# A change to a kernel

A Trainium2 kernel in raw Bass. Each change is traced through the code before it is run; then its result is given, and at the end why.

## The inputs

From the reference program:

~~~python
D_MODEL = 1024
BATCH = 1
SEQ = 256
DEPTH = 2
CHUNK = 64
N_MIXERS = 2
N_LAYERS_A = (DEPTH + N_MIXERS - 1) // N_MIXERS
N_LAYERS_B = DEPTH // N_MIXERS
CONV_A_WIDTH = 31
CONV_B_WIDTH = 3
N_GROUPS = 4
EXPERTS_PER_GROUP = 8
N_EXPERTS = N_GROUPS * EXPERTS_PER_GROUP
TOP_K = 2
D_EXPERT = D_MODEL // 2
ROUTE_BLOCK = 128
ALPHA = (2.0 * DEPTH) ** 0.25
BETA = (8.0 * DEPTH) ** -0.25
LN_EPS = 1e-5
HEAD_DIM = 64
ROPE_THETA = 10000.0
A_HEADS = 8
A_CONFIGS = ((128, 1), (512, 4), (2048, 16))
B_HEADS = 8
B_KV_HEADS = 2
B_WINDOW = 128
C_HEADS = 8
IDX_HEADS = 8
IDX_DIM = 64
TOPK_MAX = 256
QUERY_BLOCK = 128
BAND_BLOCK = 128
D_FF = 2816
DN_ALPHA = (2 * DEPTH) ** 0.25
DN_BETA = (8 * DEPTH) ** -0.25
A_W = A_HEADS * HEAD_DIM
B_QW = B_HEADS * HEAD_DIM
B_KW = B_KV_HEADS * HEAD_DIM
C_W = C_HEADS * HEAD_DIM
D_IN = sum(IN_SIZES)
_drawn_inputs = setup_inputs
def setup_inputs(seed=0):
    out = dict(first_inputs(seed))
    for name, value in second_inputs(seed + 1).items():
        if name != "x":
            out[name + "_2"] = value
    return out
def setup_inputs(seed=0):
    import zlib
    import numpy as np
    out = dict(_drawn_inputs(seed))
    spreads = {}
    factors = {'a_b_in': 6.142,
     'a_b_dw': 4.054,
     'a_ln_g': 15.743,
     'a_ln_b': 15.8,
     'a_b_out': 8.837,
     'r_b_group': 11.284,
     'r_b_expert': 7.376,
     'sink_b_2': 23.839,
     'mix_ln_b': 2.694,
     'ffn_ln_g': 2.783,
     'ffn_ln_b': 2.968}
    for name, (base, spread) in spreads.items():
        noise = np.random.default_rng([zlib.crc32(name.encode()), seed]).standard_normal(out[name].shape)
        drawn = base * np.exp(spread * noise) if base else spread * noise
        out[name] = __import__('jax').numpy.asarray(drawn.astype(out[name].dtype))
    for name, factor in factors.items():
        out[name] = (out[name] * factor).astype(out[name].dtype)
    return out
~~~

## The kernel

This version passes the check below. Parts that the changes do not touch are left out, as marked.

~~~python
from collections import namedtuple
from contextlib import ExitStack
import numpy as np
import concourse.bass as bass
from concourse import mybir
F32 = mybir.dt.float32
F32R = mybir.dt.float32r
U32 = mybir.dt.uint32
I32 = mybir.dt.int32
ALU = mybir.AluOpType
ACT = mybir.ActivationFunctionType
AX = mybir.AxisListType.X
P = 128
T = 256
D = 1024
KC = 8
E = 32
# ... lines 18 to 20 left out
ALPHA = (2.0 * DEPTH) ** 0.25
EPS = 1e-5
NEG = -1e30
# ... lines 24 to 26 left out
NSLOT = 8
# ... lines 28 to 38 left out
C_ID, C_INV, C_SAME, C_MA, C_MB, C_MC, C_IO, C_IG, C_TRI, C_I5 = 0, 128, 129, 161, 545, 929, 1313, 1345, 1377, 1505
NFIRST = 161
NCONST = 2017
NVAL = 200
CAP = 64
# ... lines 44 to 120 left out
        self.make, self.sems, self.value, self.count, self.owner, self.blank, self.now = make, {}, {}, {}, {}, True, None
    def mark(self, name, *label, by=1):
        if name not in self.sems:
            self.sems[name] = self.make(name)
        assert self.owner.setdefault(name, self.now) == self.now, (name, label)
        self.count[name] = self.count.get(name, 0) + by
        if self.blank:
            self.value[name, label] = self.count[name]
        assert self.value[name, label] >= self.count[name], (name, label)
        return self.sems[name], by
    def at(self, name, *label):
        if self.blank and (name, label) not in self.value:
            return None, 1
        assert self.value[name, label] > 0
        return self.sems[name], self.value[name, label]
# ... lines 136 to 166 left out
    first = [("feat", ("qi", f)) for f in range(4)] + [("vals",)] + [("feat", ("qc", f)) for f in range(4)]
    for n, step in enumerate(first):
# ... lines 169 to 224 left out
    for step in gates[7:] + branch("a"):
        proj(*step)
    return out
def program(nc, I, out):
    with ExitStack() as ctx:
        def sb(name, shape, dt=F32):
            return ctx.enter_context(nc.sbuf_tensor(name, shape, dt))
        sig = Signals(lambda name: ctx.enter_context(nc.semaphore(name)))
        mark, at = sig.mark, sig.at
        const = sb("const", [P, NCONST])
        ident = const[:, C_ID:C_ID + P]
        tri = const[:, C_TRI:C_TRI + P]
        i5 = const[:, C_I5:C_I5 + 512]
        ones = sb("ones", [P, P])
        ring = sb("ring", [P, NSLOT, SLOT])
        xa = sb("xa", [P, 2, D])
        vv = sb("vv", [P, 2, D])
# ... lines 242 to 244 left out
        hh, hl = hx[:, 0, :, :], hx[:, 1, :, :]
# ... lines 246 to 260 left out
        small = sb("small", [P, 512])
# ... lines 262 to 267 left out
        cnt = sb("cnt", [P, E])
# ... lines 269 to 272 left out
        YB = [ctx.enter_context(nc.psum_tensor(f"y{i}", [P, 512], F32)) for i in range(4)]
        WB = [ctx.enter_context(nc.psum_tensor(f"w{i}", [P, 512], F32)) for i in range(4)]
        def area(off, *shape):
            return area_of(arena, off, *shape)
        nhalf = small[:, 0:1]
        ca = small[:, 8:16]
        st = small[:, 32:56].rearrange("p (t h s) -> p t h s", t=2, h=2)
        mv = small[:, 64:68].rearrange("p (t s) -> p t s", t=2)
        ve_ = small[:, 72:74]
# ... lines 282 to 287 stand in the diff
        tmpA = area(2304, 4, T)
        accA = area(3328, KC, T)
        u4 = area(5376, SHIFTED, 4, UW)
        ang, kq, red, posi = area(5376, T), area(5632, T), area(5888, T), area(6144, T).bitcast(I32)
        tap = area(13056, CW * CONV_V + 8 * GROUPS)
        dw = tap[:, 0:CW * CONV_V].rearrange("p (j f) -> p j f", j=CW)
        dw4 = tap[:, CW * CONV_V:].rearrange("p (a g) -> p a g", a=8)
        cw_flat = [tile[:, :, :].rearrange("p a b -> p (a b)")[:, 768 * q:768 * q + 768] for tile in (vv, lnp) for q in range(2)]
# ... lines 296 to 306 left out
        hid = area(0, 4, T)
        upb = ht[:, 1, :, :]
        vh = zsp[:, :, :, :].rearrange("p a b t -> p (a b t)").rearrange("p (t d) -> p t d", t=2)
        vl = wsp[:, 0:2, 1, :]
        lg = area(0, 2, 40)
        m8 = area(80, 2, 2, 8)
        ix = area(112, 2, 2, 8).bitcast(U32)
        sc = area(144, 2, 8)
# ... lines 315 to 321 stand in the diff
        jk = area(504, 4, 32)
        oo = area(632, 2, 32)
        xg = area(768, 2, KC, 512)
        row_b = area(768, D)
        Sg = wsp[:, 0:2, 0, :].rearrange("p u (t n) -> p u t n", t=2)
        Cg = area(8960, 2, 2, 512)
# ... lines 328 to 338 left out
        n_t = ht[:, :, :, :].rearrange("p a b t -> p (a b t)").rearrange("p (t f n) -> p t f n", t=2, f=KC)
# ... lines 340 to 358 left out
        oh = zsp[:, :, 0, :]
        ol = zsp[:, :, 1, :]
# ... lines 361 to 369 left out
        pieces, units, first = [], [], {}
# ... lines 371 to 440 left out
        for kc in range(KC):
# ... lines 442 to 448 left out
        for kc in range(KC):
# ... lines 450 to 453 left out
        for kc in range(KC):
# ... lines 455 to 538 left out
        def halves(i):
            m = int(np.prod(units[i].shape))
            tile, at_ = place[i]
            return tile[:, at_, 0, 0:m], tile[:, at_, 1, 0:m]
# ... lines 543 to 573 left out
        def low_done(i):
            return at("w_low", i)
# ... lines 576 to 620 left out
        def by_four(a):
            return a.rearrange("p (g q k) -> p g k q", g=2, k=4)
        def in_chunks(a):
            return a.rearrange("p (g k q) -> p g k q", g=2, k=4)
        def by_two(a):
            return a.rearrange("p (q c) -> p q c", c=2)
        def sync_engine(sp):
            def late(l):
                sp.wait_ge(*at("late_blocks", l))
                any_ = sp.value_load(blk_n[0:1, 0:1], min_val=0, max_val=1)
                with sp.If(any_ != 0):
                    sp.drain().then_inc(late_all[l], 1)
                    sp.wait_ge(late_all[l], 5)
                    with sp.Fori(0, 3) as r:
                        with sp.Fori(0, E) as x:
                            here = sp.value_load(blk_n[0:1, bass.ds(r * E + x + 1, 1)], min_val=0, max_val=1)
                            with sp.If(here != 0):
                                for h in range(2):
                                    for u, nm in enumerate(("e_w_gate", "e_w_up")):
                                        dst = ring[:, 2 * h + u, :].rearrange("p (k n) -> p k n", k=4)
                                        src = I[nm][l].rearrange("e (h p k) n -> p h e k n", h=2, p=P)[:, h, bass.ds(x, 1), :, :]
                                        sp.dma_start(dst, src[:, 0, :, :]).then_inc(late_dma, 16)
                                    dst = ring[:, 4 + h, :].rearrange("p (k n) -> p k n", k=2)
# ... lines 644 to 673 left out
            for n, piece in enumerate(pieces):
# ... lines 675 to 692 left out
                if n >= NSLOT:
                    if pieces[n - NSLOT]["units"]:
                        for i in pieces[n - NSLOT]["units"]:
                            sp.wait_ge(*low_done(i))
# ... lines 697 to 709 left out
        def tensor_engine(pe):
            def ada(l, cb, kc):
                n = piece_of["ada", l, cb, kc]
                if kc == 0:
                    if (l, cb) == (0, 0):
                        pe.wait_ge(*at("act_c", 0))
                    elif (l, cb) == (1, 1):
                        pe.wait_ge(*at("norm_v", "mix0", "gated", 0, 1))
# ... lines 718 to 727 left out
            def ada_turn(l, cb):
                pe.wait_ge(*at("ada_row", l, cb))
                if (l, cb) == (0, 1):
                    pe.wait_ge(*at("ada_col", 0, 0))
# ... lines 732 to 738 stand in the diff
                    ins = pe.transpose(ada_cols(l, cb)[:, j * P:(j + 1) * P], mrow[:, j * P:(j + 1) * P], ident)
                ins.then_inc(*mark("ada_turned", l, cb))
# ... lines 741 to 755 left out
            def router_shift(l):
                pe.wait_ge(*at("route_v", "router", l))
# ... lines 758 to 765 left out
                pe.matmul(o, ones[0:1, 0:1], rb[:, l, :], start=False, stop=True).then_inc(*mark("route_pe", "shift", l))
            def router(l, n):
                for t in range(2):
                    if t:
                        keep_busy(WB[2], 4)
                    for h in range(2):
                        pe.wait_ge(*at("norm_v", n, "scale", t, h))
                        if (t, h) == (1, 1):
                            pe.wait_ge(*at("route_s", "row", l))
                        for q in range(4):
                            f = 4 * h + q
                            ins = pe.transpose(WB[2 * t + h][:, q * P:(q + 1) * P], vv[:, t, f * P:(f + 1) * P], ident)
                        ins.then_inc(*mark("route_pe", "turned", l, t, h))
# ... lines 779 to 785 stand in the diff
            def first_two_x(i):
                def product(u, w, h, start=False):
                    for kc in range(KC):
                        if u == 0 and w == 0 and kc % 2 == 0:
                            pe.wait_ge(*(hi_done if h is hh else lo_done)(kc // 2))
                        ins = pe.matmul(a_pair(0)[u], halves(i + u)[w][:, kc * P:(kc + 1) * P], h[:, kc, :], start=start and kc == 0,
                                        stop=h is hl and kc == KC - 1)
                    return ins
                for u in range(2):
                    pe.wait_ge(*at("w_high", i + u))
                    product(u, 0, hh, True)
                for u in range(2):
                    pe.wait_ge(*low_done(i + u))
                    product(u, 1, hh)
# ... lines 800 to 811 stand in the diff
                    pe.matmul(bank[:, 0:T], ident, vecs[:, 0:T], start=True, stop=True)
            def to_feature_later(n):
                for t in range(2):
                    if n[0:3] == "ffn" and t == 0:
                        keep_busy(WB[3], 5)
                    elif n[0] == "n" and t == 1:
                        keep_busy(WB[0], 2)
# ... lines 819 to 825 left out
            def first_two(dsts, i, n):
                parts = [halves(i + u) for u in range(2)]
                for u in range(2):
                    pe.wait_ge(*at("w_high", i + u))
# ... lines 830 to 833 left out
                for u in range(2):
                    pe.wait_ge(*low_done(i + u))
                    for kc in range(KC):
                        pe.matmul(dsts[u], parts[u][1][:, kc * P:(kc + 1) * P], hh[:, kc, :], start=False, stop=False)
                for u in range(2):
# ... lines 839 to 842 left out
                    ins.then_inc(*mark("w_used", i + u))
# ... lines 844 to 861 left out
            def proj_wide(dst, i):
                wh, wl = halves(i)
# ... lines 864 to 871 left out
            def row_half(k, n, i, zh, zl, t, h):
                wh, wl = halves(i)
# ... lines 874 to 885 left out
            def last_rows(key, n, unit_of, z_of, kept=0):
                def part(k, t, h):
# ... lines 888 to 983 left out
            def mixer_b():
                i0 = first["b"]
                for f in range(KC):
# ... lines 987 to 1004 left out
                    if f == 3:
                        pe.wait_ge(*at("x_part", 1, 1))
                        spread(1, 0, YB[2:4])
                pe.wait_ge(*at("gate_wide", 1, 0, 1))
                pe.wait_ge(*at("ada_col", 1, 2))
                out_rows("b_out")
# ... lines 1011 to 1031 stand in the diff
                    i = banks[0] % 4
                    banks[0] += 1
                    if i in freed:
# ... lines 1035 to 1037 left out
                def gather_half(part, q):
                    b = bank("xg_v" if q % 2 else "xg_s", l, "half", part, q)
                    if q == 0:
                        pe.wait_ge(*at("chosen", "half", l, part))
                    for k in range(2):
                        kc = 2 * q + k
# ... lines 1044 to 1050 stand in the diff
                def gather(g, kc):
                    u = g % 2
                    b = bank("xg_v" if kc % 2 else "xg_s", l, g, kc)
                    if kc == 0:
                        pe.wait_ge(*at("chosen", l, g))
                    for t in range(2):
                        for j, a in enumerate((vh, vl)):
                            ins = pe.matmul(b[:, :], a[:, t, kc * P:(kc + 1) * P], Sg[:, u, t, :], start=t == 0 and j == 0,
                                            stop=t == 1 and j == 1)
                    ins.then_inc(*mark("gathered", l, g, kc))
# ... lines 1061 to 1073 stand in the diff
                        else:
                            for v in range(2):
                                np_ = piece_of["up", l, e_, 2 * h + v]
                                pe.wait_ge(*at(f"ring{np_ % NSLOT}", np_))
                            two = ring[:, np_ % NSLOT - 1:np_ % NSLOT + 1, :]
                        r4 = two.rearrange("p u (k n) -> p k u n", k=4)
# ... lines 1080 to 1254 left out
            def hybrid(key, l, n):
# ... lines 1256 to 1280 left out
                for s in steps:
# ... lines 1282 to 1302 left out
                    elif s[0] in ("vals", "va"):
                        w = T if s[0] == "va" else NVAL
                        b = free_proj()
# ... lines 1306 to 1332 stand in the diff
                        _, br, g = s
                        if (br, g) == ("c", 0):
# ... lines 1335 to 1429 left out
        def vector_engine(ve):
            def ada_col(l, cb):
                ve.wait_ge(*at("ada_turned", l, cb))
                src = ada_cols(l, cb)[:, :].rearrange("p (j g r) -> p j g r", j=4, g=4)[:, :, :, 0]
                dst = mcol[:, l, cb * 16:(cb + 1) * 16].rearrange("p (g j) -> p j g", g=4)
# ... lines 1435 to 1490 left out
            def norm(n, gate):
# ... lines 1492 to 1494 left out
                def half(t, h):
# ... lines 1496 to 1510 left out
                        ve.scalar_tensor_tensor(v, y[:, :], gate / ALPHA, xs, ALU.mult, ALU.add).then_inc(*mark("norm_v", n, "gated", t, h))
# ... lines 1512 to 1516 left out
                        ve.tensor_tensor(v, v, xs, ALU.add).then_inc(*mark("norm_v", n, "added", t, h))
# ... lines 1518 to 1573 left out
            def x_part(t):
                for h in range(2):
                    part = slice(h * 512, (h + 1) * 512)
# ... lines 1577 to 1580 left out
            def new_x(n, t, h):
                part = slice(h * 512, (h + 1) * 512)
# ... lines 1583 to 1679 left out
            def mixer_b():
# ... lines 1681 to 1706 left out
                for k in range(KC):
                    weight_lows(ve, first["b_out"] + min(k + AHEAD + 1, KC))
                    if k == 3:
                        fold_mix(1)
            def moe(l, n):
                def v(label, make):
                    if prior[0] is not None:
                        ve.wait_ge(*at("route_v", l, *prior[0]))
# ... lines 1715 to 1790 stand in the diff
                        ve.wait_ge(*at("gathered", "half", l, 1, 3))
                    elif g == 3:
# ... lines 1793 to 1795 left out
                    ve.wait_ge(*at("route_v", l, "sg3"))
                    for t in range(2):
                        ve.tensor_scalar(Sg[:, u, t, :], i5, sg[:, g, 2 * t:2 * t + 1], None, ALU.is_equal).then_inc(
                            *mark("chosen", l, g, t))
                        ve.wait_ge(*at("chosen", l, g, t))
                        ve.scalar_tensor_tensor(Sg[:, u, t, :], i5, sg[:, g, 2 * t + 1:2 * t + 2], Sg[:, u, t, :].bitcast(F32),
                                                ALU.is_equal, ALU.add).then_inc(*mark("chosen", l, g))
                def weigh(g, t):
# ... lines 1804 to 1809 stand in the diff
                        ve.wait_ge(*at("weighed", l, g, 0, 2))
                    elif g:
                        ve.wait_ge(*at("weighed", l, g - 1, 1, 2))
                    ve.tensor_scalar(tmpc, i5, sg[:, g, 2 * t + 1:2 * t + 2], sc[:, t, 6:7], ALU.is_equal, ALU.mult).then_inc(
# ... lines 1814 to 1819 left out
                def many_tokens():
                    v(("all",), lambda: ve.tensor_copy(slot_all[:, :], slot))
                    for r in range(1, 4):
                        v(("over", r), lambda: ve.tensor_scalar(jk[:, 0, 0:4], rk, float(CAP * r), float(CAP * (E - 1)), ALU.is_ge, ALU.mult))
# ... lines 1824 to 1829 left out
                    ve.wait_ge(*at("route_v", l, "most"))
                    ve.tensor_scalar(blk_n[:, 0:1], most, float(CAP), None, ALU.is_gt).then_inc(*mark("late_blocks", l))
                def gathered_half(part, q):
                    ve.wait_ge(*at("gathered", "half", l, part, q))
                    ve.wait_ge(*at("route_s", "row", l))
                    for k in range(2):
                        kc = 2 * q + k
                        ve.tensor_scalar(xg[:, 0, kc, T * part:T * part + T], bank_of(("half", part, q))[:, T * k:T * k + T],
                                         ab[:, 2, kc:kc + 1], ab[:, 3, kc:kc + 1], ALU.mult, ALU.add).then_inc(
                            *mark("xg_v", l, "half", part, q))
                def gathered(g, kc):
# ... lines 1841 to 1844 left out
                    ve.tensor_scalar(xg[:, u, kc, :], bank_of(("gather", g, kc)), ab[:, 2, kc:kc + 1], ab[:, 3, kc:kc + 1], ALU.mult,
                                     ALU.add).then_inc(*mark("xg_v", l, g, kc))
# ... lines 1847 to 1854 stand in the diff
                weigh(0, 1)
                other_slots()
# ... lines 1857 to 2206 left out
        def scalar_engine(ac):
            def to_feature_x():
                def affine(u):
                    ac.wait_ge(*at("x_turned", u))
                    ac.wait_ge(*at("ab", "x", 1))
                    for q in range(2):
                        f = 2 * u + q
                        ins = ac.activation(ht[:, u, q, :], WB[u][:, q * T:(q + 1) * T], ACT.Identity, bias=ab[:, 1, f:f + 1],
                                            scale=ab[:, 0, f:f + 1])
# ... lines 2216 to 2301 left out
            def mixer_b():
                i0 = first["b"]
                for f in range(KC):
# ... lines 2305 to 2309 left out
                    ac.wait_ge(*at("w_used", i0 + 3 * f + 1))
                    ac.copy(tmpB[:, f % 4, :], (WB[2 * f % 4] if f else YB[0])[:, 0:T]).then_inc(*mark("b_raw", f))
                    weight_highs(ac, i0 + min(3 * f + 5, 3 * KC + 2))
                    ac.wait_ge(*at("w_used", i0 + 3 * f + 2))
                    ac.copy(gbB[:, f, :], WB[2 * f % 4 + 1][:, 0:T]).then_inc(*mark("b_gate", f))
                    if 1 <= f < 5:
                        z_high("b_out", f - 1, z_tiles("b_out", f - 1)[0], zB[:, f - 1, :], "b_z", f - 1)
                ac.wait_ge(*at("w_used", i0 + 3 * KC - 1))
# ... lines 2318 to 2320 left out
            def moe(l, n):
# ... lines 2322 to 2324 left out
                def gathered_half(part, q):
                    ac.wait_ge(*at("gathered", "half", l, part, q))
                    ac.wait_ge(*at("route_s", "row", l))
                    for k in range(2):
                        kc = 2 * q + k
                        ac.activation(xg[:, 0, kc, T * part:T * part + T], bank_of(("half", part, q))[:, T * k:T * k + T], ACT.Identity,
                                      bias=ab[:, 3, kc:kc + 1], scale=ab[:, 2, kc:kc + 1]).then_inc(*mark("xg_s", l, "half", part, q))
                def gathered(g, kc):
# ... lines 2333 to 2336 left out
                    ac.activation(xg[:, u, kc, :], bank_of(("gather", g, kc)), ACT.Identity, bias=ab[:, 3, kc:kc + 1],
                                  scale=ab[:, 2, kc:kc + 1]).then_inc(*mark("xg_s", l, g, kc))
                def norm_row(name, v, h):
                    if (v, h) == (0, 0):
                        ac.wait_ge(*(at("ring_read", "early", "down", l, 0) if name[0:3] == "mix" else x_done(f"mix{l}")))
                    ac.wait_ge(*at("scale_rows", name, v, h))
                    ac.activation(lnp[:, v, h * 512:(h + 1) * 512], bank_of((name, v, h)), ACT.Copy,
                                  scale=1.0 if name == "ffn1" else ALPHA).then_inc(*mark("ln_scaled", name, v, h))
# ... lines 2345 to 2362 stand in the diff
                    gathered_half(0, q)
                if l == 0:
                    ada_row(1, 1)
                for e_ in range(E + 3):
# ... lines 2367 to 2372 left out
                    if e_ < E:
                        if e_ % 2 == 0:
# ... lines 2375 to 2379 left out
                            ac.copy(wrow[:, i, :], bank_of(("weights", e_ // 2))[:, T:T + P]).then_inc(*mark("ct", "weights", l, e_ // 2))
                            ac.copy(ct[:, i, :], bank_of(("weights", e_ // 2))[:, 0:T]).then_inc(*mark("ct", l, e_ // 2))
# ... lines 2382 to 2386 left out
                    if e_ % 2 == 0 and 2 <= e_ <= E:
                        p = e_ // 2 - 1
                        ac.wait_ge(*at("ye", l, e_ - 1))
                        ac.copy(yh[:, p % 2, :, :], ye[:, p % 2, :, :]).then_inc(*mark("ct", "high", l, p))
# ... lines 2391 to 2424 left out
            def hybrid(key, l):
# ... lines 2426 to 2432 left out
                for s in steps:
# ... lines 2434 to 2445 left out
                    elif s[0] == "raw":
                        r = ropes.index(s[1])
                        name, f = s[1]
                        step = ("feat", s[1])
# ... lines 2450 to 2453 left out
                        ac.activation(raw[:, r % 2, :], WB[projs.index(step) % 2][:, 0:T], ACT.Copy,
                                      scale=0.125 if name in ("qc", "qb", "qa") else 1.0).then_inc(*mark("roped_raw", key, s[1]))
# ... lines 2456 to 2458 left out
                    elif s[0] == "spread":
                        k, half = divmod(s[1] // 2, 2)
# ... lines 2461 to 2481 left out
                    elif s[0] == "softmax":
# ... lines 2483 to 2486 left out
                        for q in range(2):
                            for t, (a, z) in enumerate(SEG):
                                k = 2 * q + t
                                ins = ac.activation(sm[:, 2 * u + q, a:z], sm[:, 2 * u + q, a:z], ACT.Exp, bias=nmx[:, k:k + 1],
                                                    accum_out=dn[:, k:k + 1])
# ... lines 2492 to 2542 left out
        def pool_engine(po):
# ... lines 2544 to 2547 left out
            def new_x(n):
                for t in range(2):
                    po.wait_ge(*at("norm_v", n, "scale", t, 1))
                    if t == 0:
                        po.wait_ge(*at("ln_scaled", n, 1, 1))
                    po.tensor_tensor(xa[:, t, :], vv[:, t, :], lnp[:, 0, :], ALU.mult).then_inc(*mark("x_new", n, t, 0))
                    po.wait_ge(*at("x_new", n, t, 0))
                    po.tensor_tensor(xa[:, t, :], xa[:, t, :], lnp[:, 1, :], ALU.add).then_inc(*mark("x_new", n, t))
            def z_low(key, k, lo, src, hi):
                po.wait_ge(*at("z_hi", key, k))
                po.tensor_tensor(lo, src, hi.bitcast(F32), ALU.subtract).then_inc(*mark("z_lo", key, k))
            def mixer_a():
# ... lines 2560 to 2571 left out
                    shift(f)
                po.wait_ge(*at("a_var", 1))
                po.tensor_tensor(rsd, var, nhalf.to_broadcast([P, 2]), ALU.pow).then_inc(*mark("a_rsd", 0))
# ... lines 2575 to 2580 stand in the diff
                    late(l)
            def late(l):
                po.wait_ge(*at("late_blocks", l))
# ... lines 2584 to 2645 left out
                hi, lo = z_tiles("b_out", f)
# ... lines 2647 to 2658 left out
        late_pe, late_ve, late_ac, late_dma, late_in, late_step = [
            ctx.enter_context(nc.semaphore("late_" + name)) for name in ("pe", "ve", "ac", "dma", "in", "step")]
# ... lines 2661 to 2714 left out
~~~

## The check

Each version is built for the chip and then run in the instruction-level simulator with its race detector on. The run must end, and the outputs must be finite and agree with the reference within bounds. A version can fail by a data race, a semaphore race, a deadlock, NaN or inf, wrong values, a read of memory that it has not written, or a refusal by the build. The simulator fills memory that was never written with NaN and refuses most reads of bytes that still belong to an earlier tile.

## Change 1, to the kernel above

~~~diff
--- before.py
+++ after.py
@@ -282,6 +282,7 @@
         rs = small[:, 76:78]
         top = small[:, 128:144].rearrange("p (t k) -> p t k", t=2)
         most = small[:, 208:209]
+        eix = small[:, 224:228].rearrange("p (t j) -> p t j", t=2)
         var, rsd = small[:, 212:214], small[:, 214:216]
         uA = area(0, KC, 288)
         sqA = area(0, KC, T)
@@ -315,7 +316,6 @@
         ef = area(160, 2, 32)
         oh_ = area(224, 2, 2, 32)
         pen = area(352, 2, 32)
-        cum = area(416, 2, 32)
         rk = area(480, 4)
         slot = area(484, 4)
         sg = area(488, 4, 4)
@@ -732,7 +732,8 @@
                 elif (l, cb) == (1, 0):
                     pe.wait_ge(*at("a_u", KC - 1))
                 elif (l, cb) == (1, 1):
-                    pe.wait_ge(*at("route_v", 0, "lg"))
+                    pe.wait_ge(*at("route_v", 0, "lgp", 0))
+                    pe.wait_ge(*at("route_s", 0, "gsum", 0))
                 elif (l, cb) == (1, 2):
                     pe.wait_ge(*at("b_u", 0))
                 for j in range(4):
@@ -779,7 +780,7 @@
                     o = YB[1 + t][:, 0:40]
                     for kc in range(KC):
                         if kc % 4 == 0:
-                            pe.wait_ge(*at("route_v" if (t, kc) == (1, 4) else "route_s", "n_t", l, t, kc // 4))
+                            pe.wait_ge(*at("route_s", "n_t", l, t, kc // 4))
                         pe.matmul(o, n_t[:, t, kc, :], wr_n[:, kc, :], start=kc == 0, stop=False)
                     pe.wait_ge(*at("route_s", "row", l))
                     pe.matmul(o, ones[0:1, :], rb[:, l, :], start=False, stop=True).then_inc(*mark("route_pe", "logits", l, t))
@@ -800,12 +801,13 @@
                     product(u, 0, hl).then_inc(*mark("w_used", i + u))
             def proj(dst, i, m=P):
                 wh, wl = halves(i)
+                pe.wait_ge(*at("w_high", i))
+                for kc in range(KC):
+                    for h in (hh, hl):
+                        pe.matmul(dst, wh[:, kc * m:(kc + 1) * m], h[:, kc, :], start=kc == 0 and h is hh, stop=False)
                 pe.wait_ge(*low_done(i))
                 for kc in range(KC):
-                    for j, a in enumerate((wh, wl)):
-                        pe.matmul(dst, a[:, kc * m:(kc + 1) * m], hh[:, kc, :], start=kc == 0 and j == 0, stop=False)
-                for kc in range(KC):
-                    ins = pe.matmul(dst, wh[:, kc * m:(kc + 1) * m], hl[:, kc, :], start=False, stop=kc == KC - 1)
+                    ins = pe.matmul(dst, wl[:, kc * m:(kc + 1) * m], hh[:, kc, :], start=False, stop=kc == KC - 1)
                 ins.then_inc(*mark("w_used", i))
             def keep_busy(bank, times):
                 for _ in range(times):
@@ -1011,21 +1013,26 @@
             def moe(l, n):
                 key = ("moe", l)
                 router(l, n)
+                b = YB[3]
+                pe.wait_ge(*at("route_v", l, "oo", 0))
+                pe.matmul(b[:, 0:32], tri, oo[:, 0, :], start=True, stop=True).then_inc(*mark("route_pe", "ranks", l, 0))
                 if l == 0:
                     for kc in range(4, 6):
                         ada(1, 1, kc)
-                keep_busy(WB[0], 7 if l else 3)
+                else:
+                    keep_busy(WB[0], 4)
                 pe.wait_ge(*at("route_v", l, "oo", 1))
-                b = WB[2]
-                pe.matmul(b[:, 0:32], tri, oo[:, 0, :], start=True, stop=True)
-                pe.matmul(b[:, 32:64], ones[:, :], oo[:, 0, :], start=True, stop=False)
-                pe.matmul(b[:, 32:64], tri, oo[:, 1, :], start=False, stop=True)
+                w = WB[1]
+                pe.matmul(w[:, 0:32], ones[:, :], oo[:, 0, :], start=True, stop=False)
+                pe.matmul(w[:, 0:32], tri, oo[:, 1, :], start=False, stop=True).then_inc(*mark("route_pe", "ranks", l, 1))
+                pe.wait_ge(*at("route_v", l, "rk1", 0))
                 pe.matmul(b[:, 64:96], ones[:, :], oo[:, 0, :], start=True, stop=False)
-                pe.matmul(b[:, 64:96], ones[:, :], oo[:, 1, :], start=False, stop=True).then_inc(*mark("route_pe", "ranks", l))
+                pe.matmul(b[:, 64:96], ones[:, :], oo[:, 1, :], start=False, stop=True).then_inc(*mark("route_pe", "counts", l))
                 if l == 0:
                     for kc in range(6, KC):
                         ada(1, 1, kc)
-                keep_busy(WB[0], 7 if l else 3)
+                else:
+                    keep_busy(WB[0], 3)
                 banks = [0]
                 freed = {}
                 def bank(name, *label):
@@ -1044,7 +1051,7 @@
                         for t in range(2):
                             for j, a in enumerate((vh, vl)):
                                 if part == 0 and kc == 0:
-                                    pe.wait_ge(*at("route_s" if j == 0 else "route_v", "v_hi" if j == 0 else "v_lo", l, t))
+                                    pe.wait_ge(*(at("route_s", "v_hi", l, t) if j == 0 else at("v_lo", l, t)))
                                 ins = pe.matmul(b[:, T * k:T * k + T], a[:, t, kc * P:(kc + 1) * P], Sg[:, 0, t, T * part:T * part + T],
                                                 start=t == 0 and j == 0, stop=t == 1 and j == 1)
                     ins.then_inc(*mark("gathered", "half", l, part, q))
@@ -1061,13 +1068,13 @@
                 def up(e_):
                     g, u, x0 = e_ // 8, (e_ // 8) % 2, CAP * (e_ % 8)
                     b = bank("hd", l, e_)
-                    if e_ in (0, 4):
-                        pe.wait_ge(*at("xg_v", l, "half", e_ // 4, 3))
-                        pe.wait_ge(*at("xg_s", l, "half", e_ // 4, 2))
-                    elif e_ % 8 == 0:
+                    if e_ and e_ % 8 == 0:
                         pe.wait_ge(*at("xg_v", l, g, 7))
                         pe.wait_ge(*at("xg_s", l, g, 6))
                     for h in range(2):
+                        if e_ in (0, 4):
+                            pe.wait_ge(*at("xg_s", l, "half", e_ // 4, 2 * h))
+                            pe.wait_ge(*at("xg_v", l, "half", e_ // 4, 2 * h + 1))
                         if e_ == EARLY_UP:
                             pe.wait_ge(*at(("in_up0", "in_up1")[h], l))
                             two = early_up[h]
@@ -1306,27 +1313,37 @@
                         for t in range(2):
                             for kc in range(KC):
                                 if t == 0 and kc % 4 == 0:
+                                    pe.wait_ge(*at("w_high", i + kc // 4))
+                                wh, k = halves(i + kc // 4)[0], kc % 4
+                                for a in (hh, hl):
+                                    pe.matmul(b[:, t * T:t * T + w], a[:, kc, t * P:(t + 1) * P], wh[:, k * w:k * w + w],
+                                              start=kc == 0 and a is hh, stop=False)
+                            for kc in range(KC):
+                                if t == 0 and kc % 4 == 0:
                                     pe.wait_ge(*low_done(i + kc // 4))
-                                wh, wl = halves(i + kc // 4)
-                                k = kc % 4
-                                for j, (a, z) in enumerate(((hh, wh), (hl, wh), (hh, wl))):
-                                    ins = pe.matmul(b[:, t * T:t * T + w], a[:, kc, t * P:(t + 1) * P], z[:, k * w:k * w + w],
-                                                    start=kc == 0 and j == 0, stop=kc == KC - 1 and j == 2)
+                                wl, k = halves(i + kc // 4)[1], kc % 4
+                                ins = pe.matmul(b[:, t * T:t * T + w], hh[:, kc, t * P:(t + 1) * P], wl[:, k * w:k * w + w],
+                                                start=False, stop=kc == KC - 1)
                                 if t and k == 3:
                                     ins.then_inc(*mark("w_used", i + kc // 4))
                         i += 2
                     elif s[0] == "branch":
                         _, br, nh, hf = s
                         b = free_proj()
-                        pe.wait_ge(*low_done(i))
+                        pe.wait_ge(*at("w_high", i))
                         if (nh, hf) == (0, 0):
                             pe.wait_ge(*at("heads_lo", key, br, 3))
                         wh, wl = halves(i)
                         for c in range(2):
                             for k in range(4):
-                                for j, (a, z) in enumerate(((wh, oh), (wh, ol), (wl, oh))):
-                                    ins = pe.matmul(b[:, T * c:T * c + T], a[:, k * 256 + c * P:k * 256 + c * P + P], z[:, k, :],
-                                                    start=k == 0 and j == 0, stop=k == 3 and j == 2)
+                                for z in (oh, ol):
+                                    pe.matmul(b[:, T * c:T * c + T], wh[:, k * 256 + c * P:k * 256 + c * P + P], z[:, k, :],
+                                              start=k == 0 and z is oh, stop=False)
+                            if c == 0:
+                                pe.wait_ge(*low_done(i))
+                            for k in range(4):
+                                ins = pe.matmul(b[:, T * c:T * c + T], wl[:, k * 256 + c * P:k * 256 + c * P + P], oh[:, k, :],
+                                                start=False, stop=k == 3)
                         ins.then_inc(*mark("w_used", i))
                         i += 1
                     elif s[0] == "scores":
@@ -1715,76 +1732,91 @@
                     prior[0] = label
                     make().then_inc(*mark("route_v", l, *label))
                 prior = [None]
-                t_tok = [None, None]
-                def both(name, make, after=None):
-                    for t in range(2):
-                        if t_tok[t] is not None:
-                            ve.wait_ge(*at("route_v", l, *t_tok[t]))
-                        if after is not None:
-                            ve.wait_ge(*at("route_s", l, after, t))
-                        t_tok[t] = (name, t)
-                        make(t).then_inc(*mark("route_v", l, name, t))
-                    prior[0] = t_tok[1]
+                done = [None, None]
+                def step(name, t, make):
+                    if done[t] is not None:
+                        ve.wait_ge(*at("route_v", l, done[t], t))
+                    done[t] = name
+                    make().then_inc(*mark("route_v", l, name, t))
+                def groups(t):
+                    b = YB[1 + t]
+                    ve.wait_ge(*at("route_pe", "logits", l, t))
+                    step("gmax", t, lambda: ve.max(m8[:, t, 0, :], b[:, 0:8]))
+                    step("gidx", t, lambda: ve.max_index(ix[:, t, 0, :], m8[:, t, 0, :], b[:, 0:8]))
+                    step("gf", t, lambda: ve.tensor_copy(sc[:, t, 2:3], ix[:, t, 0, 0:1]))
+                    step("pen", t, lambda: ve.tensor_scalar(pen[:, t, :], const[:, C_IG:C_IG + 32], sc[:, t, 2:3], NEG, ALU.not_equal, ALU.mult))
+                def best(t):
+                    step("lgp", t, lambda: ve.tensor_tensor(lg[:, t, 8:40], YB[1 + t][:, 8:40], pen[:, t, :], ALU.add))
+                    step("emax", t, lambda: ve.max(m8[:, t, 1, :], lg[:, t, 8:40]))
+                def indices(t):
+                    step("eidx", t, lambda: ve.max_index(ix[:, t, 1, :], m8[:, t, 1, :], lg[:, t, 8:40]))
+                    step("ef", t, lambda: ve.tensor_copy(eix[:, t, :], ix[:, t, 1, 0:2]))
+                def hits(t):
+                    for j in range(2):
+                        step(f"oh{j}", t, lambda: ve.tensor_scalar(oh_[:, t, j, :], const[:, C_IO:C_IO + 32], eix[:, t, j:j + 1], None, ALU.is_equal))
+                    step("oo", t, lambda: ve.tensor_tensor(oo[:, t, :], oh_[:, t, 0, :], oh_[:, t, 1, :], ALU.add))
+                def negatives(t):
+                    step("gneg", t, lambda: ve.tensor_scalar(sc[:, t, 7:8], m8[:, t, 0, 0:1], -1.0, None, ALU.mult))
+                    step("eneg", t, lambda: ve.tensor_scalar(sc[:, t, 0:1], m8[:, t, 1, 0:1], -1.0, None, ALU.mult))
+                def ranks(t):
+                    ve.wait_ge(*at("route_pe", "ranks", l, t))
+                    b = (YB[3], WB[1])[t]
+                    for j in range(2):
+                        i = 2 * t + j
+                        step(f"rk{j}", t, lambda: ve.tensor_tensor_reduce(jk[:, i, :], oh_[:, t, j, :], b[:, 0:32], 1.0, 0.0,
+                                                                          ALU.mult, ALU.add, rk[:, i:i + 1]))
+                def slots(t):
+                    two = slice(2 * t, 2 * t + 2)
+                    step("slot", t, lambda: ve.scalar_tensor_tensor(slot[:, two], eix[:, t, :], float(CAP), rk[:, two], ALU.mult, ALU.add))
+                    step("spill", t, lambda: ve.tensor_scalar(jk[:, 2 * t, 0:2], rk[:, two], float(CAP), -1e6, ALU.is_ge, ALU.mult))
+                    step("sg0", t, lambda: ve.tensor_tensor(sg[:, 0, two], slot[:, two], jk[:, 2 * t, 0:2], ALU.add))
+                def choose_half(part, t):
+                    cols = slice(T * part, T * part + T)
+                    ve.wait_ge(*at("route_v", l, "sg0", t))
+                    ve.tensor_scalar(Sg[:, 0, t, cols], i5[:, cols], sg[:, 0, 2 * t:2 * t + 1], None, ALU.is_equal).then_inc(
+                        *mark("chosen", "half", l, part, t))
+                    ve.wait_ge(*at("chosen", "half", l, part, t))
+                    ve.scalar_tensor_tensor(Sg[:, 0, t, cols], i5[:, cols], sg[:, 0, 2 * t + 1:2 * t + 2],
+                                            Sg[:, 0, t, cols].bitcast(F32), ALU.is_equal, ALU.add).then_inc(
+                        *mark("chosen", "half", l, part))
+                def token_weights():
+                    for name, after, make in (
+                            ("w1", "e2", lambda t: ve.tensor_scalar(sc[:, t, 4:5], sc[:, t, 3:4], 1.0, None, ALU.add)),
+                            ("w2", "gsum", lambda t: ve.tensor_tensor(sc[:, t, 4:5], sc[:, t, 4:5], sc[:, t, 1:2], ALU.mult)),
+                            ("w3", None, lambda t: ve.reciprocal(sc[:, t, 5:6], sc[:, t, 4:5])),
+                            ("w4", None, lambda t: ve.tensor_tensor(sc[:, t, 6:7], sc[:, t, 5:6], sc[:, t, 3:4], ALU.mult))):
+                        for t in range(2):
+                            if after is not None:
+                                ve.wait_ge(*at("route_s", l, after, t))
+                            step(name, t, lambda: make(t))
                 if l == 0:
                     ve.wait_ge(*at("in_rest", 0))
+                ve.wait_ge(*at("w_used", first["a_out" if l == 0 else "b_out"] + KC - 1))
+                groups(0)
+                best(0)
+                indices(0)
+                hits(0)
+                negatives(0)
+                groups(1)
+                ranks(0)
+                best(1)
+                indices(1)
+                hits(1)
+                slots(0)
+                choose_half(0, 0)
+                negatives(1)
+                ranks(1)
+                slots(1)
+                choose_half(0, 1)
+                for t in range(2):
+                    choose_half(1, t)
+                prior[0] = ("sg0", 1)
+                ve.wait_ge(*at("route_pe", "counts", l))
+                v(("cnt",), lambda: ve.tensor_copy(cnt[:, :], YB[3][:, 64:96]))
+                if l == 0:
                     ve.wait_ge(*at("in_more", 0))
                     for i in range(2):
                         ve.tensor_copy(sink[:, :, :, i], sinkr[:, :].rearrange("p (l h) -> p l h", l=2)).then_inc(*mark("sinks", i))
-                ve.wait_ge(*at("w_used", first["a_out" if l == 0 else "b_out"] + KC - 1))
-                for t in range(2):
-                    if t:
-                        ve.wait_ge(*at("route_pe", "turned", l, 1, 1))
-                        ve.tensor_copy(n_t[:, 1, 4:8, :].rearrange("p f n -> p (f n)"), WB[3][:, :]).then_inc(
-                            *mark("route_v", "n_t", l, 1, 1))
-                    ve.wait_ge(*at("route_s", "v_hi", l, t))
-                    ve.tensor_tensor(in_chunks(vl[:, t, :]), by_four(vv[:, t, :]), in_chunks(vh[:, t, :].bitcast(F32)), ALU.subtract).then_inc(*mark("route_v", "v_lo", l, t))
-                for t in range(2):
-                    ve.wait_ge(*at("route_pe", "logits", l, t))
-                    ve.tensor_copy(lg[:, t, :], YB[1 + t][:, 0:40]).then_inc(*mark("route_v", l, "lg"))
-                t_tok[0] = t_tok[1] = ("lg",)
-                both("gmax", lambda t: ve.max(m8[:, t, 0, :], lg[:, t, 0:8]))
-                both("gidx", lambda t: ve.max_index(ix[:, t, 0, :], m8[:, t, 0, :], lg[:, t, 0:8]))
-                both("gneg", lambda t: ve.tensor_scalar(sc[:, t, 7:8], m8[:, t, 0, 0:1], -1.0, None, ALU.mult))
-                both("gf", lambda t: ve.tensor_copy(sc[:, t, 2:3], ix[:, t, 0, 0:1]))
-                both("pen", lambda t: ve.tensor_scalar(pen[:, t, :], const[:, C_IG:C_IG + 32], sc[:, t, 2:3], NEG, ALU.not_equal, ALU.mult))
-                both("lgp", lambda t: ve.tensor_tensor(lg[:, t, 8:40], lg[:, t, 8:40], pen[:, t, :], ALU.add))
-                both("emax", lambda t: ve.max(m8[:, t, 1, :], lg[:, t, 8:40]))
-                both("eidx", lambda t: ve.max_index(ix[:, t, 1, :], m8[:, t, 1, :], lg[:, t, 8:40]))
-                both("eneg", lambda t: ve.tensor_scalar(sc[:, t, 0:1], m8[:, t, 1, 0:1], -1.0, None, ALU.mult))
-                both("ef", lambda t: ve.tensor_copy(jk[:, t, 0:2], ix[:, t, 1, 0:2]))
-                for j in range(2):
-                    both(f"oh{j}", lambda t, j=j: ve.tensor_scalar(oh_[:, t, j, :], const[:, C_IO:C_IO + 32], jk[:, t, j:j + 1], None,
-                                                                   ALU.is_equal))
-                both("oo", lambda t: ve.tensor_tensor(oo[:, t, :], oh_[:, t, 0, :], oh_[:, t, 1, :], ALU.add))
-                both("w1", lambda t: ve.tensor_scalar(sc[:, t, 4:5], sc[:, t, 3:4], 1.0, None, ALU.add), "e2")
-                both("w2", lambda t: ve.tensor_tensor(sc[:, t, 4:5], sc[:, t, 4:5], sc[:, t, 1:2], ALU.mult), "gsum")
-                both("w3", lambda t: ve.reciprocal(sc[:, t, 5:6], sc[:, t, 4:5]))
-                both("w4", lambda t: ve.tensor_tensor(sc[:, t, 6:7], sc[:, t, 5:6], sc[:, t, 3:4], ALU.mult))
-                both("e01", lambda t: ve.tensor_copy(sc[:, t, 0:2], jk[:, t, 0:2]))
-                ve.wait_ge(*at("route_pe", "ranks", l))
-                v(("cum",), lambda: ve.tensor_copy(cum[:, :, :], WB[2][:, 0:64].rearrange("p (t n) -> p t n", t=2)))
-                v(("cnt",), lambda: ve.tensor_copy(cnt[:, :], WB[2][:, 64:96]))
-                ve.wait_ge(*at("route_v", l, "cnt"))
-                for t in range(2):
-                    for j in range(2):
-                        i = 2 * t + j
-                        ve.tensor_tensor_reduce(jk[:, i, :], oh_[:, t, j, :], cum[:, t, :], 1.0, 0.0, ALU.mult, ALU.add,
-                                                rk[:, i:i + 1]).then_inc(*mark("route_v", l, "rk", i))
-                prior[0] = ("rk", 3)
-                v(("slot",), lambda: ve.scalar_tensor_tensor(slot.rearrange("p (t j) -> p t j", t=2), sc[:, :, 0:2], float(CAP),
-                                                             rk.rearrange("p (t j) -> p t j", t=2), ALU.mult, ALU.add))
-                v(("over",), lambda: ve.tensor_scalar(jk[:, 0, 0:4], rk, float(CAP), -1e6, ALU.is_ge, ALU.mult))
-                v(("sg0",), lambda: ve.tensor_tensor(sg[:, 0, :], slot, jk[:, 0, 0:4], ALU.add))
-                def choose_half(part):
-                    cols = slice(T * part, T * part + T)
-                    ve.wait_ge(*at("route_v", l, "sg0"))
-                    for t in range(2):
-                        ve.tensor_scalar(Sg[:, 0, t, cols], i5[:, cols], sg[:, 0, 2 * t:2 * t + 1], None, ALU.is_equal).then_inc(
-                            *mark("chosen", "half", l, part, t))
-                        ve.wait_ge(*at("chosen", "half", l, part, t))
-                        ve.scalar_tensor_tensor(Sg[:, 0, t, cols], i5[:, cols], sg[:, 0, 2 * t + 1:2 * t + 2],
-                                                Sg[:, 0, t, cols].bitcast(F32), ALU.is_equal, ALU.add).then_inc(
-                            *mark("chosen", "half", l, part))
                 def choose(g):
                     u = g % 2
                     if g == 2:
@@ -1804,6 +1836,8 @@
                     u = g % 2
                     if g >= 2 and t == 0:
                         ve.wait_ge(*at("ct_turned", l, 4 * (g - 2) + 3))
+                    if g == 0:
+                        ve.wait_ge(*at("route_v", l, "w4", t))
                     ve.tensor_scalar(Cg[:, u, t, :], i5, sg[:, g, 2 * t:2 * t + 1], sc[:, t, 5:6], ALU.is_equal, ALU.mult).then_inc(
                         *mark("weighed", l, g, t, 0))
                     if t == 1:
@@ -1847,8 +1881,7 @@
                 order = moe_banks(l)
                 def bank_of(what):
                     return WB[order.index(what) % 4][:, :]
-                choose_half(0)
-                choose_half(1)
+                token_weights()
                 gathered_half(0, 1)
                 weigh(0, 0)
                 gathered_half(0, 3)
@@ -2345,18 +2378,24 @@
                 ac.wait_ge(*at("route_pe", "shift", l))
                 ac.copy(ab[:, 2:4, :].rearrange("p v k -> p (v k)"), WB[3][:, 64:80]).then_inc(*mark("route_s", "scale", l))
                 ac.copy(rb[:, l, :], WB[3][0:1, 0:40]).then_inc(*mark("route_s", "row", l))
+                def turned(t, h):
+                    ac.wait_ge(*at("route_pe", "turned", l, t, h))
+                    ac.copy(n_t[:, t, 4 * h:4 * h + 4, :].rearrange("p f n -> p (f n)"), WB[2 * t + h][:, :]).then_inc(
+                        *mark("route_s", "n_t", l, t, h))
+                def row_high(t, h):
+                    ac.wait_ge(*at("norm_v", n, "scale", t, h))
+                    ac.copy(in_chunks(vh[:, t, :])[:, h, :, :], by_four(vv[:, t, :])[:, h, :, :]).then_inc(*mark("route_s", "v_hi", l, t))
+                turned(0, 0)
+                turned(0, 1)
                 for t in range(2):
-                    for h in range(2 - t):
-                        ac.wait_ge(*at("route_pe", "turned", l, t, h))
-                        ac.copy(n_t[:, t, 4 * h:4 * h + 4, :].rearrange("p f n -> p (f n)"), WB[2 * t + h][:, :]).then_inc(
-                            *mark("route_s", "n_t", l, t, h))
-                    ac.wait_ge(*at("norm_v", n, "scale", t, 1))
-                    ac.copy(in_chunks(vh[:, t, :]), by_four(vv[:, t, :])).then_inc(*mark("route_s", "v_hi", l, t))
+                    for h in range(2):
+                        row_high(t, h)
+                turned(1, 0)
+                turned(1, 1)
                 for t in range(2):
                     ac.wait_ge(*at("route_v", l, "gneg", t))
-                    ac.activation(ef[:, t, 0:4], lg[:, t, 0:4], ACT.Exp, bias=sc[:, t, 7:8], accum_out=sc[:, t, 1:2]).then_inc(
+                    ac.activation(ef[:, t, 0:4], YB[1 + t][:, 0:4], ACT.Exp, bias=sc[:, t, 7:8], accum_out=sc[:, t, 1:2]).then_inc(
                         *mark("route_s", l, "gsum", t))
-                for t in range(2):
                     ac.wait_ge(*at("route_v", l, "eneg", t))
                     ac.activation(sc[:, t, 3:4], m8[:, t, 1, 1:2], ACT.Exp, bias=sc[:, t, 0:1]).then_inc(*mark("route_s", l, "e2", t))
                 for q in (0, 2):
@@ -2575,6 +2614,10 @@
                 for f in range(KC):
                     z_low("a_out", f, hl[:, f, :], sqA[:, f, :], hh[:, f, :])
             def moe(l, n):
+                for t in range(2):
+                    po.wait_ge(*at("route_s", "v_hi", l, t))
+                    po.tensor_tensor(in_chunks(vl[:, t, :]), by_four(vv[:, t, :]), in_chunks(vh[:, t, :].bitcast(F32)), ALU.subtract).then_inc(
+                        *mark("v_lo", l, t))
                 po.wait_ge(*at("he", l, 8))
                 new_x("mix0" if l == 0 else "mix1")
                 if not sig.blank:
~~~

### Trace

1. Hunks in order.
 - `eix` is added at `small[:, 224:228]`, and `cum` is removed.
 - `ada_turn(1,1)` waits on `lgp 0` and `gsum 0`.
 - `router` takes every `n_t` from `route_s`.
 - `proj` runs the high weights first.
 - `moe` on PE puts ranks in `YB[3][:, 0:32]` and `WB[1][:, 0:32]`, counts in `YB[3][:, 64:96]`.
 - `gather_half` waits on `v_lo`, and `up` splits its waits by `h`.
 - `vals` and `branch` are reordered.
 - The vector routing chain is split per `t` and reads logits from `YB[1+t]`.
 - `weigh` waits on `w4`, and `token_weights` is new.
 - The scalar engine makes all of `n_t`, and `v_hi` in halves.
 - Pool makes `vl`.

2. `eix`: columns 224 to 227 of 512. Printed neighbours are 208, 212:216, 128:144 and 76:78, with no overlap. Some uses of `small` are left out. Its writer is `ef`, `tensor_copy(eix[:, t, :], ix[:, t, 1, 0:2])`, before `hits` and `slots`. `sc[:, t, 0:1]` no longer receives the index, and `slot` reads `eix`, so `eneg` survives for the activation `e2`.

3. Is the DVE chain ordered? `step` waits on `done[t]` before each instruction. For t=0 it runs gmax, gidx, gf, pen, lgp, emax, eidx, ef, oh0, oh1, oo, gneg, eneg, rk0, rk1, slot, spill, sg0, and then, in `token_weights`, w1, w2, w3, w4. Every read of a predecessor's bytes has its wait. The lambdas over `j` and `t` run at once, so late binding does no harm. `rk0` writes `jk[:, 2t, :]` and `spill` rewrites two columns after `rk1`: ordered.

4. Operands: `gmax` and `gidx` read `YB[1+t][:, 0:8]`; the Trainium skill's PSUM page allows VectorE reads of any dtype and at most one tensor input from PSUM, with the match-value/find-index pair exempt. `lgp` takes `YB` and `pen`; `tensor_tensor_reduce` takes `oh_` and `b`. Each has one PSUM input. `lg[:, t, 0:8]` is now unwritten, but the exponential also moved to `YB[1 + t][:, 0:4]`, and `best` writes 8:40 before reading it.

5. Can DVE and ACT meet in `YB[1]`? ACT waits on `gneg 0`, behind `lgp 0`, the last DVE read of `YB[1]`. DVE goes on to `YB[2]`. For `YB[2]` ACT waits on `gneg 1`, again behind `lgp 1`. No collision.

6. `YB[3]`: PE writes 0:32 after `oo 0`, and DVE reads it in `rk0`, `rk1` of t=0 after `ranks 0`. PE writes 64:96 in the same bank only after `at("route_v", l, "rk1", 0)`. DVE reads 64:96 after `counts`. The bank alternates cleanly. The second `start=True` clears only bits; the first group is finished and read.

7. Does the `ada(1,1)` row sum live in `YB[3]`? The lines are left out. Its first `kc` waits on `norm_v mix0 gated 0 1`, a first-token-tile event, which points away from a t=1 bank. `ada_turn(1,1)` now waits for the two last readers of `YB[1]`, consistent with columns there. Nothing printed conflicts.

8. `WB[1]`: it held `turned(0,1)`; the logits matmul waited on `n_t 0 1`, so the ACT read is over before ranks 1. Its next writer is half 0, q=1. q=0 waits on `chosen half l 0`; `mark` overwrites the label's value, so this is the increment of `choose_half(0, 1)`, which follows `ranks(1)`. Ordered. `keep_busy(WB[0])` likewise follows the wait on `n_t 0 0`.

9. Rank values: t=0 is tri·oo0, t=1 is ones·oo0 + tri·oo1, counts are ones·(oo0+oo1). Identical to the old sums.

10. Deadlock trace. PE issues both logits before waiting for `oo 0`. `n_t 1 0` and `n_t 1 1` come from ACT, after `row_high(1,1)`, which needs only `norm_v scale 1 1`. DVE `groups(1)` needs logits 1; `ranks(0)` needs PE after `oo 0`; `ranks(1)` needs PE after `oo 1`, issued by `hits(1)` earlier. ACT's `gneg`, `eneg` waits come after all `n_t` copies. `token_weights` needs `e2 1`, which needs `eneg 1`, earlier on DVE. No cycle.

11. `row_high`: group index `h` of `by_four(vv)` is features 512h to 512h+511, exactly what `scale t h` covers. The label `("v_hi", l, t)` ends at the second half, so Pool and PE wait for both. Overwriting `zsp` while PE still reads it? ACT has passed `turned 0 0`, which PE issues after the mixer's matmuls, and the TensorE page states matmuls complete in program order.

12. Pool `v_lo`: reads `vv` and `vh`, all SBUF, after `v_hi`. `vl` is `wsp[:, 0:2, 1, :]`; its former readers are the mixer's PE matmuls, covered through `v_hi` and `turned 0 0`. The operation is the same subtract-with-bitcast form as `z_low` on Pool. It has its own semaphore name, so `owner` holds. PE waits on `at("v_lo", l, t)` before the first low read for each t. Pool issues it before `he 8`, so it does not wait on its own consumer. Overwrites of `vv` come behind the gathers, which waited on it.

13. `proj`: could `hl` be read before it is written, since `low_done` used to come first? The `x` path's `first_two_x` waits on `lo_done` for its low activations. In the other paths the waits in `first_two`, lines 839 to 842, are left out, so the printed lines do not settle them. The three products are complete: high×hh, high×hl, low×hh. The start flag falls on `kc == 0 and h is hh`, the stop flag on the last low.

14. `vals`: for t=0 `w_high` is met at kc=0 and 4, then lows at 0 and 4; `w_used` fires at t=1, kc=3 and 7, after every high read. The t=1 start comes once t=0's group has ended. `branch`: `heads_lo 3` precedes `ol`; the low wait at c=0 covers c=1. c=0's group closes before c=1 starts.

15. `up`: for e_=0, h=0 waits `xg_s` q=0 and `xg_v` q=1, which are kc 0 to 3; h=1 waits q=2 and q=3, kc 4 to 7. Piece `2h+v` pairs with chunks 4h to 4h+3. e_=4 has the same with part 1. e_=8 takes the group branch.

16. `weigh(0, t)` waits `w4 t`; the `route_v` count there lies past `cnt`, so `cnt`'s `YB[3]` read is also finished before the output sums need that bank. `prior[0] = ("sg0", 1)` matches a label that `step` marks.

17. `in_more` moved behind the routing for l=0, with `sink` copies. Do `C_IO`, `i5` or `tri` arrive with it? `in_rest` is still awaited first, and the printed use after `in_more` is only `sinkr`. The loads are left out, so this rests on the name; it is the main open point.

18. Weighing: the riskiest new access is the second write into `YB[3]` beside DVE's t=0 rank reads, closed by `pe.wait_ge(*at("route_v", l, "oo", 1))`, since DVE marks `oo 1` after `rk1 0`; `pe.wait_ge(*at("route_v", l, "rk1", 0))` only repeats it. The move of `vl` to Pool closes on `v_hi` and `v_lo`. No printed line shows a fault; left-out input loads, the `hl` waits and users of `small` leave some doubt. The forecast is a pass.

Verdict before the run: it passes the check (chance of passing: 77 in 100).

### Result

The version passed the check.

## Why change 1 passed

A near version failed with a data race:

~~~text
PsumBankConflict: PSUM bank conflict (core 0): DVE READ(y3) and the earlier PE WRITE(y3) both use PSUM bank 3, partitions 0-31, and nothing orders them: the earlier instruction is PE instruction #958 and engine DVE is only synchronized with PE instructions through #956.
Prior Instruction I-2912 :  PE Matmult out=[dt.float32@y3_set+64:[[512, 128], [1, 32]]] in=[dt.float32@arena_set+664:[[13312, 128], [1, 32]], dt.float32@ones_set:[[128, 128], [1, 128]]] start_tensor_calc=False stop_tensor_calc=True tile_size=(128, 128) tile_position=(0, 0)  update:S[route_pe]++1
[cut]
~~~

From that version to this one (the hunks that bear on the fault; one other is left out):

~~~diff
--- before.py
+++ after.py
@@ -1023,6 +1023,8 @@
                     keep_busy(WB[0], 4)
                 pe.wait_ge(*at("route_v", l, "oo", 1))
-                pe.matmul(b[:, 32:64], ones[:, :], oo[:, 0, :], start=True, stop=False)
-                pe.matmul(b[:, 32:64], tri, oo[:, 1, :], start=False, stop=True).then_inc(*mark("route_pe", "ranks", l, 1))
+                w = WB[1]
+                pe.matmul(w[:, 0:32], ones[:, :], oo[:, 0, :], start=True, stop=False)
+                pe.matmul(w[:, 0:32], tri, oo[:, 1, :], start=False, stop=True).then_inc(*mark("route_pe", "ranks", l, 1))
+                pe.wait_ge(*at("route_v", l, "rk1", 0))
                 pe.matmul(b[:, 64:96], ones[:, :], oo[:, 0, :], start=True, stop=False)
                 pe.matmul(b[:, 64:96], ones[:, :], oo[:, 1, :], start=False, stop=True).then_inc(*mark("route_pe", "counts", l))
@@ -1759,12 +1761,13 @@
                 def ranks(t):
                     ve.wait_ge(*at("route_pe", "ranks", l, t))
+                    b = (YB[3], WB[1])[t]
                     for j in range(2):
                         i = 2 * t + j
-                        step(f"rk{j}", t, lambda: ve.tensor_tensor_reduce(jk[:, i, :], oh_[:, t, j, :], YB[3][:, 32 * t:32 * t + 32], 1.0, 0.0,
+                        step(f"rk{j}", t, lambda: ve.tensor_tensor_reduce(jk[:, i, :], oh_[:, t, j, :], b[:, 0:32], 1.0, 0.0,
                                                                           ALU.mult, ALU.add, rk[:, i:i + 1]))
                 def slots(t):
                     two = slice(2 * t, 2 * t + 2)
                     step("slot", t, lambda: ve.scalar_tensor_tensor(slot[:, two], eix[:, t, :], float(CAP), rk[:, two], ALU.mult, ALU.add))
-                    step("over", t, lambda: ve.tensor_scalar(jk[:, 2 * t, 0:2], rk[:, two], float(CAP), -1e6, ALU.is_ge, ALU.mult))
+                    step("spill", t, lambda: ve.tensor_scalar(jk[:, 2 * t, 0:2], rk[:, two], float(CAP), -1e6, ALU.is_ge, ALU.mult))
                     step("sg0", t, lambda: ve.tensor_tensor(sg[:, 0, two], slot[:, two], jk[:, 2 * t, 0:2], ALU.add))
                 def choose_half(part, t):
~~~

The tightest spot is `YB[3]`, which holds the first rank product and later the counts. PE writes `b[:, 0:32]`, DVE reads it in `rk0` and `rk1` for t=0, and PE then writes `b[:, 64:96]`. Those are disjoint columns of one bank. The rule, from the message and the Trainium skill's PSUM page, is that two engines must be ordered per bank and quadrant, whatever the columns. The line that orders them is `pe.wait_ge(*at("route_v", l, "oo", 1))`, placed before the counts matmuls: DVE marks `oo 1` after `rk1 0`, so the later wait on `rk1 0` adds nothing; DVE later waits on `counts` before `cnt`.

The near version had neither the wait on `rk1 0`, which is redundant here, nor the separate `WB[1]`. It put ranks 0, ranks 1 and counts all in `YB[3]`, and PE issued the counts right behind ranks 1. Its message shows `y3_set+64` written by a matmul with start False and stop True, the second counts matmul, against a DVE read of y3 synchronized only through #956. That read is likely a rank reduce: DVE had waited on `ranks`, not on `counts`. In the passing version `ranks(1)` reads `WB[1]`, so the counts in `YB[3]` can run beside it, and `ranks(0)` is finished before they start.

The trace in hindsight. The forecast was right. The move of ranks 1 to `WB[1]` (step 8) decided it; step 6 covers the t=0 reads left in `YB[3]`. Step 7 rested on left-out lines for the place of the ada row sum, step 13 on the left-out `hl` waits, step 17 on the name `in_more` for what arrives with it, and step 2 on unseen users of `small`. The pass in the simulator settles these doubts for the check, and nothing about the chip.

To carry over. When a change puts several small matmul results into one PSUM bank and another engine starts reading the first before the last is written, check for a wait from that reader's last read to the next matmul into the bank, even where the columns are disjoint.
